# A change to a kernel

A Trainium2 kernel in raw Bass. Each change is traced through the code before it is run; then its result is given, and at the end why.

## The inputs

From the reference program:

~~~python
D_MODEL = 1024
BATCH = 1
SEQ = 512
DEPTH = 1
DEC_BATCH = 8
DEC_SEQ = 16
PAST_LEN = 256
CHUNK = 64
N_META = 16
META_CHUNK = -1
Q_BLOCK = 128
D_CONV = D_MODEL
CONV_W = 3
N_HEADS = 8
D_QK = 64
D_V = 2 * D_QK
D_ATTN = N_HEADS * D_V
PROJ_SIZES = (D_CONV, D_CONV, D_CONV, N_HEADS * 2 * D_QK, N_HEADS * 2 * D_QK, D_ATTN, D_MODEL, D_MODEL)
PROJ_SPLITS = (D_CONV, 2 * D_CONV, 3 * D_CONV, 3 * D_CONV + N_HEADS * 2 * D_QK, 3 * D_CONV + N_HEADS * 4 * D_QK, 3 * D_CONV + N_HEADS * 4 * D_QK + D_ATTN, 3 * D_CONV + N_HEADS * 4 * D_QK + D_ATTN + D_MODEL)
D_PROJ = 3 * D_CONV + N_HEADS * 4 * D_QK + D_ATTN + 2 * D_MODEL
N_GROUPS = 4
EXP_PER_GROUP = 8
N_EXPERTS = N_GROUPS * EXP_PER_GROUP
TOP_K_INNER = 2
D_EXPERT = D_MODEL // 4
ALPHA = (2.0 * DEPTH) ** 0.25
BETA = (8.0 * DEPTH) ** -0.25
LN_EPS = 1e-5
RMS_EPS = 1e-5
kernel_name = 'hybrid_conv_diffattn_hmoe_stream_step'
_drawn_inputs = setup_inputs
def setup_inputs(seed: int = 0) -> dict:
    key = jax.random.key(seed)
    ks = jax.random.split(key, 24)
    nrm = jax.random.normal
    f32 = jnp.float32
    return {
        'x_prompt': nrm(ks[0], (BATCH, SEQ, D_MODEL), f32),
        'x_sample': nrm(ks[1], (DEC_BATCH, DEC_SEQ, D_MODEL), f32),
        'cache_k': nrm(ks[2], (DEPTH, DEC_BATCH, N_META + PAST_LEN, N_HEADS, 2 * D_QK), f32),
        'cache_v': nrm(ks[3], (DEPTH, DEC_BATCH, N_META + PAST_LEN, N_HEADS, D_V), f32),
        'state_conv': nrm(ks[4], (DEPTH, DEC_BATCH, CONV_W - 1, D_CONV), f32),
        'meta_tokens': nrm(ks[5], (N_META, D_MODEL), f32),
        'w_in': nrm(ks[6], (DEPTH, D_MODEL, D_PROJ), f32) * D_MODEL ** -0.5,
        'conv_w': nrm(ks[7], (DEPTH, CONV_W, D_CONV), f32) * CONV_W ** -0.5,
        'lambda_qk': nrm(ks[8], (DEPTH, 4, D_QK), f32) * 0.1,
        'subln_g': 1.0 + 0.02 * nrm(ks[9], (DEPTH, D_V), f32),
        'w_branch': nrm(ks[10], (DEPTH, 2, D_CONV, D_MODEL), f32) * D_CONV ** -0.5,
        'w_out': nrm(ks[11], (DEPTH, D_MODEL, D_MODEL), f32) * (D_MODEL ** -0.5 * BETA),
        'ln1_g': 1.0 + 0.02 * nrm(ks[12], (DEPTH, D_MODEL), f32),
        'ln1_b': 0.02 * nrm(ks[13], (DEPTH, D_MODEL), f32),
        'w_group': nrm(ks[14], (DEPTH, D_MODEL, N_GROUPS), f32) * D_MODEL ** -0.5,
        'b_group': 0.01 * nrm(ks[15], (DEPTH, N_GROUPS), f32),
        'w_router': nrm(ks[16], (DEPTH, D_MODEL, N_EXPERTS), f32) * D_MODEL ** -0.5,
        'b_router': 0.01 * nrm(ks[17], (DEPTH, N_EXPERTS), f32),
        'w_gate_up': nrm(ks[18], (DEPTH, N_EXPERTS, D_MODEL, 2 * D_EXPERT), f32) * D_MODEL ** -0.5,
        'w_down': nrm(ks[19], (DEPTH, N_EXPERTS, D_EXPERT, D_MODEL), f32) * (D_EXPERT ** -0.5 * BETA),
        'ln2_g': 1.0 + 0.02 * nrm(ks[20], (DEPTH, D_MODEL), f32),
        'ln2_b': 0.02 * nrm(ks[21], (DEPTH, D_MODEL), f32),
    }
def setup_inputs(seed=0):
    import zlib
    import numpy as np
    out = dict(_drawn_inputs(seed))
    spreads = {}
    factors = {'subln_g': 6.148, 'b_group': 174.034, 'b_router': 8.0, 'ln2_g': 25.573, 'ln2_b': 23.831}
    for name, (base, spread) in spreads.items():
        noise = np.random.default_rng([zlib.crc32(name.encode()), seed]).standard_normal(out[name].shape)
        drawn = base * np.exp(spread * noise) if base else spread * noise
        out[name] = jnp.asarray(drawn.astype(out[name].dtype))
    for name, factor in factors.items():
        out[name] = (out[name] * factor).astype(out[name].dtype)
    return out
~~~

## The kernel

This version passes the check below. Parts that the changes do not touch are left out, as marked.

~~~python
from contextlib import ExitStack
import concourse.bass as bass
import numpy as np
from concourse import mybir
F32 = mybir.dt.float32
F32R = mybir.dt.float32r
U32 = mybir.dt.uint32
I32 = mybir.dt.int32
ALU = mybir.AluOpType
ACT = mybir.ActivationFunctionType
AX = mybir.AxisListType
P = 128
D = 1024
KT = D // P
META, SEQ, STREAMS, NEW, PAST = 16, 512, 8, 16, 256
SAMPLE = STREAMS * NEW
T = META + SEQ + SAMPLE
TOK = SEQ + SAMPLE
HALF = T // 2
TB = TOK // P
# ... lines 21 to 24 left out
OWN = 2
# ... lines 26 to 29 left out
MASKED = -1e30
EXPERTS, PER_GROUP, GROUPS = 32, 8, 4
DE = 256
SPARE = (2 * TOK) // (P + 1)
BLOCKS = EXPERTS + SPARE
# ... lines 35 to 37 left out
UNITS = ["h", "cg", "bg", "gc", "ga", "k", "v", "q"]
NU = len(UNITS)
C_ID, C_SPREAD, C_MASK, C_UPPER = 0, 128, 384, 640
C_GROUP, C_EXPERT, C_BLOCK, C_FIRST, C_SIGN, C_TOKEN, C_COLUMN = 768, 800, 832, 848, 880, 881, 892
# ... lines 42 to 61 left out
def wait(eng, sem, value):
    if not isinstance(value, int) or value > 0:
        eng.wait_ge(sem, value)
def slab(nc, ctx, name, floats):
    base = (nc.sbuf_base + 31) // 32 * 32
    ctx.enter_context(nc.sbuf_tensor(name, [P, floats], F32))
    return lambda name, shape, dt, at: nc.alloc_sbuf_tensor_at(name, shape, dt, offset=base + 4 * at)
def project_and_attend(nc, d, keep):
    with ExitStack() as ctx:
        sb = lambda name, shape, dt=F32: ctx.enter_context(nc.sbuf_tensor(name, shape, dt))
        pb = lambda name, shape: ctx.enter_context(nc.psum_tensor(name, shape, F32))
        sem = lambda name: ctx.enter_context(nc.semaphore(name))
        yc, ya, const = keep["yc"], keep["ya"], keep["const"]
# ... lines 75 to 83 left out
        at = (OWN + 1) * (STREAMS * P + P)
# ... lines 85 to 121 left out
        s = {n: sem("a_" + n) for n in names}
        x_in = [sem("a_x_in0"), sem("a_x_in1")]
        w_in_sem = [sem("a_w_in0"), sem("a_w_in1")]
        gate_stored = [sem("a_gate_stored0"), sem("a_gate_stored1")]
        gate_in = [sem("a_gate_in0"), sem("a_gate_in1")]
        evicted = [sem("a_evicted0"), sem("a_evicted1")]
# ... lines 128 to 150 left out
        def columns(u, half):
            first, w = (0, HALF) if UNITS[u] in ("h", "cg", "k", "v") else (META, TOK // 2)
# ... lines 153 to 156 left out
        def _(sp):
            sp.dma_start(const[:], d["const"][:, 0:C_COLUMN]).then_inc(s["const_in"], 16)
            sp.dma_start(meta_rows, d["meta_tokens"]).then_inc(s["meta_in"], 16)
            for b in range(TB):
# ... lines 161 to 163 left out
                if b == 0:
                    sp.dma_start(state_rows, d["state_conv"][0].rearrange("s j d -> (s j) d")).then_inc(s["state_in"], 16)
                    sp.dma_start(lam_in[:], d["lambda_qk"].rearrange("l a b -> l (a b)").to_broadcast((P, 256))).then_inc(s["lam_in_sem"], 16)
# ... lines 167 to 211 left out
        def _(pe):
            pe.wait_ge(s["const_in"], 16)
            for f in range(2 * TB + 2):
                b, half = divmod(f, 2)
                rows, w = (x_rows[b % 2], P) if b < TB else (meta_rows, META)
# ... lines 217 to 380 left out
        def _(act):
            act.wait_ge(s["lam_sums"], 1)
            act.activation(lam[:, 2:4], lam[:, 0:2], ACT.Exp).then_inc(s["lam_exp"], 1)
            for f in range(2 * TB + 2):
                b, half = divmod(f, 2)
                w, at = (P, META + P * b) if b < TB else (META, 0)
                bank = (bank_t, bank_o)[f % 2][:].rearrange("p (k c) -> p k c", k=4)
                act.wait_ge(s["turned"], f + 1)
                act.copy(x_hi[:, 4 * half:4 * half + 4, at:at + w], bank[:, :, 0:w]).then_inc(s["turned_hi"], 1)
# ... lines 390 to 443 left out
            def take_output(i, n, first, w):
                act.wait_ge(s["o_full"], fill_o(i, n) + 1)
                act.copy(ya[:, bass.ds(i - 1, 1), first:first + w].rearrange("p a t -> p (a t)"), bank_o[:, 0:w])
                act.activation(square[:, first:first + w], bank_o[:, 0:w], ACT.Square).then_inc(s["o_free"], 1)
            def take_rows(i, n):
                if n == 0:
                    wait(act, s["kv_stored"], 96 * i)
                rows = (k_rows, v_rows)[n]
                act.wait_ge(s["t_full"], rows_t(i, n) + 1)
                act.copy(rows[:, 0:QB, :], bank_t[:].rearrange("p (t c) -> p t c", c=P)).then_inc(s["t_free"], 1)
                act.wait_ge(s["r_full"], 2 * i + n + 1)
                act.copy(rows[:, 4, :], bank_r[:, 0:P])
                act.copy(rows[0:META, 5, :], bank_r[0:META, P:2 * P]).then_inc(s["r_free"], 1)
                act.wait_ge(s["t_free"], rows_t(i, n) + 1)
                act.wait_ge(s["r_free"], 2 * i + n + 1)
                for which in ("kv"[n],):
                    out = d["new_" + which + "_prompt"][0, 0, :, bass.ds(i, 1), :].rearrange("t a c -> t (a c)")
                    act.dma_start(out[0:META, :], rows[0:META, 5, :]).then_inc(s["kv_stored"], 16)
                    act.dma_start(out[META:META + SEQ, :].rearrange("(b p) c -> p b c", p=P), rows[:, 0:QB, :]).then_inc(s["kv_stored"], 16)
                    out = d["new_" + which + "_sample"][0, :, :, bass.ds(i, 1), :].rearrange("s q a c -> (s q) (a c)")
                    act.dma_start(out, rows[:, 4, :]).then_inc(s["kv_stored"], 16)
# ... lines 465 to 543 left out
        def _(v):
# ... lines 545 to 556 left out
            v.sem_inc(s["lam_sums"], 1)
# ... lines 558 to 564 left out
            for f in range(2 * TB + 2):
                b, half = divmod(f, 2)
                w, at = (P, META + P * b) if b < TB else (META, 0)
                bank = (bank_t, bank_o)[f % 2][:].rearrange("p (k c) -> p k c", k=4)
                v.wait_ge(s["turned_hi"], f + 1)
                v.tensor_tensor(x_lo[:, 4 * half:4 * half + 4, at:at + w], bank[:, :, 0:w],
                                x_hi[:, 4 * half:4 * half + 4, at:at + w].bitcast(F32), ALU.subtract).then_inc(s["turned_lo"], 1)
            v.drain()
            v.sem_inc(s["o_free"], 1)
            v.wait_ge(s["taps_in"], 16 * KT)
            v.wait_ge(s["hist_done"], 1)
            def split(i, u, pair=None):
                n = NU * i + u if pair is None else 2 * pair + u
                v.wait_ge(s["split_hi"], n + 1)
                v.tensor_tensor(w_lo[:, u % 2], w_raw[:, u % 2], w_hi[:, u % 2].bitcast(F32), ALU.subtract).then_inc(s["split_lo"], 1)
            def evict_cg(i):
                n = NU * i + 1
                for half in range(2):
# ... lines 583 to 585 left out
                    v.tensor_tensor(u_buf[:, lo:hi], bank_u[half][:, 0:HALF], h_buf[:, lo:hi], ALU.mult).then_inc(evicted[half], 1)
# ... lines 587 to 603 left out
            def evict_bg(i):
                n = NU * i + 2
                for half in range(2):
                    w = TOK // 2
                    v.wait_ge(s["half_done"], 2 * n + half + 1)
                    v.tensor_tensor(yc[:, bass.ds(i, 1), w * half:w * (half + 1)].rearrange("p a t -> p (a t)"),
                                    bank_u[half][:, 0:w], conv[:, w * half:w * (half + 1)], ALU.mult).then_inc(evicted[half], 1)
# ... lines 611 to 614 left out
            def maximum(i, n, w):
                for m in range(2):
# ... lines 617 to 626 left out
                    v.tensor_scalar(neg_max[:, m:m + 1], neg_max[:, m:m + 1], -SCALE, None, ALU.mult).then_inc(max_ready[m], 1)
            def spread_rows(i):
# ... lines 629 to 635 left out
                v.sem_inc(s["spread_ready"], 1)
# ... lines 637 to 642 left out
            def combine_maps(i, b):
# ... lines 644 to 651 left out
                v.scalar_tensor_tensor(mix[:, b % 2, 0:w], prob[:, 1, 0:w], inv[:, 2:3], mix[:, b % 2, 0:w], ALU.mult, ALU.add).then_inc(s["mix_ready"], 1)
# ... lines 653 to 660 left out
            def split_conv():
                for k in range(KT):
                    v.wait_ge(s["yc_hi_done"], k + 1)
                    v.tensor_tensor(x_lo[:, k, 0:TOK], yc[:, k], x_hi[:, k, 0:TOK].bitcast(F32), ALU.subtract).then_inc(s["yc_lo_done"], 1)
            def split_head(k):
                v.wait_ge(s["ya_hi_done"], k + 1)
                v.tensor_tensor(ya_lo[:, k], ya[:, k], ya_hi[:, k].bitcast(F32), ALU.subtract).then_inc(s["ya_lo_done"], 1)
            def evict_branch(br, m, par):
                n = BRANCH[br] + m
                v.wait_ge(s["gate_ready"], KT * br + m + 1)
                for half in range(2):
                    cols = slice(TOK // 2 * half, TOK // 2 * (half + 1))
                    v.wait_ge(s["half_done"], 2 * n + half + 1)
                    to = one(yc, m, cols) if br == 0 else gated[:, cols]
                    v.tensor_tensor(to, bank_u[half][:, 0:TOK // 2], gate[:, par, cols], ALU.mult).then_inc(evicted[half], 1)
            def lay_out_q(i):
                for half in range(2):
                    v.wait_ge(evicted[half], NU * i + 8)
                for m in range(2):
                    r = slice(64 * m, 64 * m + 64)
# ... lines 681 to 721 left out
            def second_branch(q, par, end):
# ... lines 723 to 729 left out
                v.tensor_tensor(one(yc, m), gated, one(yc, m), ALU.add).then_inc(s["merged_done"], 1)
                v.wait_ge(s["merged_hi"], m + 1)
                v.tensor_tensor(one(x_lo, m), one(yc, m), one(x_hi, m).bitcast(F32), ALU.subtract)
# ... lines 733 to 739 left out
def moments(v, pre, stats, mv, scratch, steps):
# ... lines 741 to 745 left out
    v.tensor_scalar(scratch[:, 2:3], mv[:, 0:1], -1.0, None, ALU.mult).then_inc(steps[0], 1)
def scale_shift(v, out, centered_rows, scratch, gain, shift, n, steps):
    v.wait_ge(steps[1], n)
    v.reciprocal(scratch[:, 1:2], scratch[:, 0:1])
    v.drain()
    v.scalar_tensor_tensor(centered_rows, centered_rows, scratch[:, 1:2], gain, ALU.mult, ALU.mult)
    v.drain()
    return v.tensor_tensor(out, centered_rows, shift, ALU.add)
def route(nc, d, keep):
    with ExitStack() as ctx:
        sb = lambda name, shape, dt=F32: ctx.enter_context(nc.sbuf_tensor(name, shape, dt))
        pb = lambda name: ctx.enter_context(nc.psum_tensor(name, [P, 512], F32))
        sem = lambda name: ctx.enter_context(nc.semaphore("r_" + name))
        m_hi, m_lo, const, h = keep["x_hi"], keep["x_lo"], keep["const"], keep["h"]
        weights, eid = keep["weights"], keep["eid"]
        ident = const[:, C_ID:C_ID + P]
# ... lines 762 to 765 left out
        pre, hT = free[:, 0:2 * D].rearrange("p (b n) -> p b n", n=D), free[:, 2 * D:3 * D].rearrange("p (k c) -> p k c", k=KT)
        ln_g, ln_b = free[:, 3 * D:4 * D], free[:, 4 * D:5 * D]
        w_router, b_router = sb("w_router_sb", [P, KT, 36]), sb("b_router_sb", [P, 36])
        stats, mv, scratch, eps = sb("stats", [P, 12]), sb("mv", [P, 2]), sb("scratch1", [P, 4]), sb("eps1", [P, 1])
        logits = sb("logits", [P, TB, 36])
        group8, top8, idx8 = sb("group8", [P, TB, 8]), sb("top8", [P, TB, 8]), sb("idx8", [P, TB, 8], U32)
        pick_f = sb("pick_f", [P, 4, TB])
        masked, offm = sb("masked", [P, TB, EXPERTS]), sb("offm", [P, TB, EXPERTS])
        first, second, both = (sb(n, [P, TB, EXPERTS]) for n in ("first", "second", "both"))
        shifted, expd = sb("shifted", [P, TB, 8]), sb("expd", [P, TB, 8])
        soft = sb("soft", [P, 6, TB])
        ones, zeros = sb("ones1", [P, P]), sb("zeros1", [P, EXPERTS])
# ... lines 778 to 783 stand in the diff
        over = sb("over", [P, TB, EXPERTS])
        ahead = sb("ahead", [P, TB + 1, EXPERTS])
        choice_f, above = sb("choice_f", [P, BLOCKS]), sb("above", [P, BLOCKS])
        choice, token = keep["choice"], keep["token"]
        slot_f = sb("slot_f", [P, 2, TB])
# ... lines 789 to 799 stand in the diff
        def _(sp):
            for k in range(KT):
                if k >= 2:
                    sp.wait_ge(split_lo, k - 1)
                    sp.dma_start(w_raw[:, k % 2], d["w_out"][0, P * k:P * (k + 1), :]).then_inc(w_loaded[k % 2], 16)
                if 2 <= k < 4:
                    sp.dma_start(x_rows[:, k - 2], d["x_prompt"][0, P * (k - 2):P * (k - 1), :]).then_inc(x_loaded[k - 2], 16)
                if k == 3:
                    sp.dma_start(column[:], d["const"][:, C_COLUMN:C_END]).then_inc(small_in, 16)
                    sp.dma_start(ln_g, d["ln1_g"].to_broadcast((P, D))).then_inc(small_in, 16)
                    sp.dma_start(ln_b, d["ln1_b"].to_broadcast((P, D))).then_inc(small_in, 16)
                    sp.dma_start(b_router[:, 0:4], d["b_group"].to_broadcast((P, 4))).then_inc(small_in, 16)
                    sp.dma_start(b_router[:, 4:36], d["b_router"].to_broadcast((P, 32))).then_inc(small_in, 16)
                    sp.dma_start(w_router[:, :, 0:4], d["w_group"][0].rearrange("(k p) n -> p k n", p=P)).then_inc(small_in, 16)
                    sp.dma_start(w_router[:, :, 4:36], d["w_router"][0].rearrange("(k p) n -> p k n", p=P)).then_inc(small_in, 16)
# ... lines 815 to 827 left out
            sp.wait_ge(out_done, TB)
# ... lines 829 to 833 left out
        def _(pe):
            def out_rows(b):
                wait(pe, taken, b - 1)
                for k in range(KT):
                    pe.wait_ge(split_lo, k + 1)
                    rows = slice(P * b, P * (b + 1))
                    for strip in range(2):
                        out, cols = bank[b % 2][strip][:], slice(512 * strip, 512 * (strip + 1))
                        pe.matmul(out, m_hi[:, k, rows], w_hi[:, k, cols], start=(k == 0), stop=False)
                        pe.matmul(out, m_hi[:, k, rows], w_lo[:, k, cols], start=False, stop=False)
                        last = pe.matmul(out, m_lo[:, k, rows], w_hi[:, k, cols], start=False, stop=(k == KT - 1))
                last.then_inc(out_done, 1)
            def router(b):
# ... lines 847 to 849 left out
                    last = pe.transpose(bank_h[k // 4][:, P * (k % 4):P * (k % 4 + 1)], h[:, b, P * k:P * (k + 1)], ident)
                    if k % 4 == 3:
                        last.then_inc(h_turned, 1)
                pe.wait_ge(h_taken, 2 * b + 2)
# ... lines 854 to 867 stand in the diff
            last = pe.matmul(bank_c[:, 256:256 + EXPERTS * TB], ones[:], flat, start=True, stop=True)
# ... lines 869 to 874 stand in the diff
        def _(act):
            for k in range(KT):
                act.wait_ge(w_loaded[k % 2], 16 * (k // 2 + 1))
                act.copy(w_hi[:, k], w_raw[:, k % 2]).then_inc(split_hi, 1)
            act.wait_ge(consts_done, 1)
            for b in range(TB):
                center(act, pre[:, b % 2, :], pre[:, b % 2, :], mv, scratch, eps, b + 1, (var_ready, root_done))
                for half in range(2):
                    act.wait_ge(h_turned, 2 * b + half + 1)
                    wait(act, logits_done, b)
                    act.copy(hT[:, 4 * half:4 * half + 4, :], bank_h[half][:].rearrange("p (k c) -> p k c", k=4)).then_inc(h_taken, 1)
            up_raw, down_raw, (up_hi, _), (down_hi, _) = keep["up_raw"][0], keep["down_raw"][0], keep["up_parts"], keep["down_parts"]
            act.wait_ge(out_done, TB)
            act.wait_ge(keep["up_in"][0], 16)
            for x in range(4):
                act.copy(up_hi[:, 2 * x:2 * x + 2, :], up_raw[:, 2 * x:2 * x + 2, :]).then_inc(keep["up_hi_done"], 1)
# ... lines 891 to 900 stand in the diff
                g.wait_ge(keep["up_hi_done"], x + 1)
                g.tensor_tensor(up_lo[:, t, :], keep["up_raw"][0][:, t, :], up_hi[:, t, :].bitcast(F32), ALU.subtract).then_inc(keep["up_lo_done"], 1)
# ... lines 903 to 908 stand in the diff
            v.memset(zeros[:], 0.0)
# ... lines 910 to 915 stand in the diff
            v.wait_ge(small_in, SMALL)
            for b in range(TB):
                v.wait_ge(out_done, b + 1)
                v.wait_ge(x_loaded[b % 2], 16 * (b // 2 + 1))
                p = pre[:, b % 2, :]
                for strip in range(2):
                    cols = slice(512 * strip, 512 * (strip + 1))
                    last = v.scalar_tensor_tensor(p[:, cols], x_rows[:, b % 2, cols], ALPHA, bank[b % 2][strip][:], ALU.mult, ALU.add)
                last.then_inc(taken, 1)
# ... lines 925 to 978 stand in the diff
            v.tensor_copy(ahead[:, 1:TB + 1, :], bank_c[:, 256:256 + EXPERTS * TB].rearrange("p (b e) -> p b e", b=TB))
            v.drain()
            for b in range(1, TB):
# ... lines 982 to 993 stand in the diff
            v.drain()
            v.scalar_tensor_tensor(tmp, starts, float(EXPERTS - 1), const[:, C_EXPERT:C_EXPERT + EXPERTS], ALU.add, ALU.subtract)
            v.tensor_scalar(offm[:], over[:], float(P), float(P), ALU.is_ge, ALU.mult)
            v.drain()
            v.tensor_tensor(offm[:], offm[:], per_expert[:, 2:3, :].to_broadcast((P, TB, EXPERTS)), ALU.mult)
            v.tensor_tensor(over[:], over[:], const[:, C_FIRST:C_FIRST + EXPERTS].rearrange("p (a e) -> p a e", a=1).to_broadcast((P, TB, EXPERTS)), ALU.add)
            v.drain()
            v.tensor_tensor(offm[:], offm[:], over[:], ALU.add)
            v.drain()
            for n, hot in enumerate((first, second)):
                v.tensor_tensor(masked[:], hot[:], offm[:], ALU.mult)
                v.drain()
                v.tensor_reduce(slot_f[:, n, :], masked[:], AX.X, ALU.add)
                v.drain()
            all_slots = slot_f[:].rearrange("p n b -> p (n b)")
            v.tensor_scalar(block_f[:], all_slots, 1.0 / P, -(P - 1) / 2 / P, ALU.mult, ALU.add)
            v.drain()
            for shift in (ROUND, -ROUND):
                v.tensor_scalar(block_f[:], block_f[:], shift, None, ALU.add)
# ... lines 1013 to 1022 stand in the diff
            v.tensor_reduce(eid_f[:, 0:SPARE], compare[:], AX.X, ALU.add)
            v.drain()
            v.tensor_scalar(eid_f[:, 0:SPARE], eid_f[:, 0:SPARE], float(EXPERTS - 1), None, ALU.min)
            v.tensor_copy(eid_f[:, SPARE:SPARE + 1], per_expert[0:1, 3, EXPERTS - 1:EXPERTS])
            v.drain()
            v.tensor_copy(eid[:], eid_f[:])
            v.wait_ge(table_done, 1)
            v.tensor_scalar(above[:], bank_h[0][:, 0:BLOCKS], 0.0, float(NONE), ALU.is_equal, ALU.mult)
            v.drain()
            v.scalar_tensor_tensor(choice_f[:], bank_h[0][:, 0:BLOCKS], -1.0, above[:], ALU.add, ALU.add)
            v.drain()
            v.tensor_copy(choice[:], choice_f[:])
            v.tensor_scalar(above[:], choice_f[:], float(TOK), -float(TOK), ALU.is_ge, ALU.mult)
            v.drain()
            v.tensor_tensor(choice_f[:], choice_f[:], above[:], ALU.add)
            v.drain()
            v.tensor_copy(token[:], choice_f[:])
def run_experts(nc, d, keep):
    with ExitStack() as ctx:
        sb = lambda name, shape, dt=F32: ctx.enter_context(nc.sbuf_tensor(name, shape, dt))
        pb = lambda name: ctx.enter_context(nc.psum_tensor(name, [P, 512], F32))
        sem = lambda name: ctx.enter_context(nc.semaphore("e_" + name))
        const, eid = keep["const"], keep["eid"]
        ident = const[:, C_ID:C_ID + P]
        up_raw, down_raw, (up_hi, up_lo), (down_hi, down_lo) = keep["up_raw"], keep["down_raw"], keep["up_parts"], keep["down_parts"]
        rows, y_rows = keep["rows"], keep["y_rows"]
# ... lines 1049 to 1052 left out
        bank_g = [pb("bank_g0"), pb("bank_g1")]
        bank_x = [pb("bank_x0"), pb("bank_x1")]
        bank_a = pb("bank_a")
        bank_d = [pb("bank_d0"), pb("bank_d1")]
        two = lambda n: [sem(n + "0"), sem(n + "1")]
# ... lines 1058 to 1066 stand in the diff
            j = j0
            while j < j1 and (j < 3 or j == j0):
                body(j, j // 2, j % 2, j == j0, j == j1 - 1)
                j += 1
            pairs = (j1 - 1 - j) // 2
# ... lines 1072 to 1076 left out
        def all_blocks(eng, stretch):
            stretch(0, EXPERTS)
            spare = eng.value_load(eid[0:1, SPARE:SPARE + 1], min_val=0, max_val=SPARE)
            with eng.If(spare > 0):
                stretch(EXPERTS, BLOCKS)
        @block.sync
        def _(sp):
            def body(j, n, par, first, last):
                if not isinstance(j, int) and keep["spare"]:
                    e = sp.value_load(eid[0:1, bass.ds(j - EXPERTS, 1)], min_val=0, max_val=EXPERTS - 1)
                elif keep["spare"]:
                    e = sp.value_load(eid[0:1, j - EXPERTS:j - EXPERTS + 1], min_val=0, max_val=EXPERTS - 1)
# ... lines 1089 to 1096 left out
                wait(sp, down_lo_done, 2 * j - 2)
                sp.dma_start(down_raw[par][:], down).then_inc(down_in[par], 16)
            def stretch(j0, j1):
                keep["spare"] = j0 > 0
                run(sp, body, j0, j1)
# ... lines 1102 to 1108 stand in the diff
                                     in_offset=bass.IndirectOffsetOnAxis(ap=token[:, j:j + 1], axis=0),
                                     bounds_check=TOK - 1, oob_is_err=False).then_inc(rows_in[j % 2], 16)
            def scatter(j):
                g.wait_ge(y_left, j + 1)
                g.wait_ge(y_right, j + 1)
# ... lines 1114 to 1129 left out
        def _(pe):
            def turn_rows(j, n, par):
                pe.wait_ge(rows_in[par], 16 * (n + 1))
                for half in range(2):
                    wait(pe, x_lo_done, 2 * j - 1 + half)
                    for k in range(4):
                        kk = 4 * half + k
                        last = pe.transpose(bank_x[half][:, P * k:P * (k + 1)], rows[:, par, P * kk:P * (kk + 1)], ident)
                    last.then_inc(x_turned, 1)
            def gate_up(j, par):
                pe.wait_ge(x_lo_done, 2 * j + 2)
                wait(pe, act_done, j - 1)
                for k in range(KT):
# ... lines 1143 to 1147 left out
                    if k % 2 == 1:
                        last.then_inc(up_used, 1)
# ... lines 1150 to 1155 left out
            def down(j, par):
# ... lines 1157 to 1159 left out
                for k in range(2):
                    pe.wait_ge(down_lo_done, 2 * j + k + 1)
                    for strip in range(2):
                        cols = slice(512 * strip, 512 * (strip + 1))
# ... lines 1164 to 1166 left out
                    last.then_inc(down_used, 1)
            def body(j, n, par, first, last):
# ... lines 1169 to 1171 left out
                if not first:
# ... lines 1173 to 1180 left out
        def _(act):
            def split_up(j, n, par):
                act.wait_ge(up_in[par], 16 * (n + 1))
                for x in range(4):
                    wait(act, up_used, 4 * j - 3 + x)
                    act.copy(up_hi[:, 2 * x:2 * x + 2, :], up_raw[par][:, 2 * x:2 * x + 2, :]).then_inc(up_hi_done, 1)
            def split_down(j, n, par):
                act.wait_ge(down_in[par], 16 * (n + 1))
                for x in range(2):
                    wait(act, down_used, 2 * j - 3 + x)
                    act.copy(down_hi[:, par, x, :], down_raw[par][:, x, :]).then_inc(down_hi_done, 1)
            def take_rows(j, par):
                for half in range(2):
                    act.wait_ge(x_turned, 2 * j + half + 1)
                    act.copy(xT_hi[:, par, 4 * half:4 * half + 4, :], bank_x[half][:].rearrange("p (k c) -> p k c", k=4)).then_inc(x_hi_done, 1)
            def store(j, par, n):
                act.wait_ge(down_used, 2 * j + 2)
                wait(act, y_stored[par], 16 * n)
                act.copy(y_rows[:, par, 0:512], bank_d[0][:]).then_inc(y_left, 1)
            def body(j, n, par, first, last):
# ... lines 1201 to 1206 left out
                act.wait_ge(up_used, 4 * j + 4)
                wait(act, act_done, j)
                act.activation(silu[:], bank_g[par][:, 0:DE], ACT.Silu).then_inc(silu_done, 1)
                if not first:
# ... lines 1211 to 1214 left out
                if j0 > 0:
                    split_up(j0, j0 // 2, 0)
                take_rows(j0, 0)
                run(act, body, j0, j1)
                store(j1 - 1, (j1 - 1) % 2, (j1 - 1) // 2)
# ... lines 1220 to 1226 stand in the diff
                    s = slice(2 * x, 2 * x + 2)
                    v.tensor_tensor(up_lo[:, s, :], up_raw[par][:, s, :], up_hi[:, s, :].bitcast(F32), ALU.subtract).then_inc(up_lo_done, 1)
            def take_rows(j, par):
                for half in range(2):
                    v.wait_ge(x_hi_done, 2 * j + half + 1)
                    s = slice(4 * half, 4 * half + 4)
                    v.tensor_tensor(xT_lo[:, par, s, :], bank_x[half][:].rearrange("p (k c) -> p k c", k=4), xT_hi[:, par, s, :].bitcast(F32),
                                    ALU.subtract).then_inc(x_lo_done, 1)
            def store(j, par, n):
                v.wait_ge(down_used, 2 * j + 2)
                wait(v, y_stored[par], 16 * n)
                v.tensor_copy(y_rows[:, par, 512:D], bank_d[1][:]).then_inc(y_right, 1)
            def body(j, n, par, first, last):
                if not last:
                    take_rows(j + 1, 1 - par)
                for x in range(0 if isinstance(j, int) and j == 0 else 2):
                    v.wait_ge(down_hi_done, 2 * j + x + 1)
                    v.tensor_tensor(down_lo[:, par, x, :], down_raw[par][:, x, :], down_hi[:, par, x, :].bitcast(F32), ALU.subtract).then_inc(down_lo_done, 1)
# ... lines 1245 to 1248 left out
                v.tensor_tensor(act_rows[:], silu[:], bank_g[par][:, DE:2 * DE], ALU.mult).then_inc(act_done, 1)
                if not first:
                    store(j - 1, 1 - par, n if par else n - 1)
                v.wait_ge(a_hi_done, j + 1)
                v.tensor_tensor(aT_lo[:], bank_a[:, 0:2 * P].rearrange("p (k c) -> p k c", k=2), aT_hi[:].bitcast(F32), ALU.subtract).then_inc(a_lo_done, 1)
# ... lines 1254 to 1260 left out
def combine(nc, d, keep):
    with ExitStack() as ctx:
        sb = lambda name, shape, dt=F32: ctx.enter_context(nc.sbuf_tensor(name, shape, dt))
        sem = lambda name: ctx.enter_context(nc.semaphore("c_" + name))
        h, weights, const = keep["h"], keep["weights"], keep["const"]
        ident = const[:, C_ID:C_ID + P]
# ... lines 1267 to 1272 left out
        picked_in = [[sem(f"picked_in{b}{n}") for n in range(2)] for b in range(TB)]
        small_in, summed, var_ready, centered, scaled, y_ready, y_stored, consts_done, diag_ready = (sem(n) for n in (
            "small_in", "summed", "var_ready", "centered", "scaled", "y_ready", "y_stored", "consts_done", "diag_ready"))
        block = ctx.enter_context(nc.Block())
        @block.sync
        def _(sp):
            for b in range(TB):
                for n in range(2):
                    sp.dma_start(picked[:, b, n, :], d["y_choice"][TOK * n + P * b:TOK * n + P * (b + 1), :]).then_inc(picked_in[b][n], 16)
                if b == 0:
                    sp.dma_start(ln_g[:], d["ln2_g"].to_broadcast((P, D))).then_inc(small_in, 16)
                    sp.dma_start(ln_b[:], d["ln2_b"].to_broadcast((P, D))).then_inc(small_in, 16)
# ... lines 1285 to 1290 left out
        def _(pe):
            strips = [slice(512 * x, 512 * (x + 1)) for x in range(2)]
# ... lines 1293 to 1295 left out
            pe.wait_ge(consts_done, 1)
# ... lines 1297 to 1309 left out
        def _(act):
            act.wait_ge(consts_done, 1)
# ... lines 1312 to 1315 left out
        def _(g):
            g.wait_ge(small_in, 32)
            for b in range(TB - 1):
                y = picked[:, b, 0, :]
                g.wait_ge(scaled, b + 1)
                g.tensor_tensor(y, y, ln_b[:], ALU.add).then_inc(y_ready, 1)
        @block.vector
        def _(v):
            def sums(b):
                y = bank_y[b % 4][:]
                v.wait_ge(summed, b + 1)
                if b >= BY_PE:
                    y = picked[:, b, 0, :]
                    v.scalar_tensor_tensor(y, h[:, b, :], ALPHA, bank_y[b % 4][:], ALU.mult, ALU.add)
                    v.drain()
                moments(v, y, stats[:, b, :], mv[:, b, :], scratch[:, b, :], (var_ready, centered))
            def finish(b):
                y = picked[:, b, 0, :]
                v.wait_ge(centered, b + 1)
                v.reciprocal(scratch[:, b, 1:2], scratch[:, b, 0:1])
# ... lines 1336 to 1339 left out
                else:
                    v.drain()
                    v.wait_ge(y_ready, TB - 1)
                    v.tensor_tensor(y, y, ln_b[:], ALU.add).then_inc(y_ready, 1)
            v.memset(eps[:], EPS)
            v.tensor_scalar(diag_alpha[:], ident, ALPHA, None, ALU.mult).then_inc(consts_done, 1)
# ... lines 1346 to 1355 left out
def program(nc, d):
    with ExitStack() as ctx:
        sb = lambda name, shape, dt=F32: ctx.enter_context(nc.sbuf_tensor(name, shape, dt))
        x_place = slab(nc, ctx, "x_slab", 2 * KT * T)
        x_hi, x_lo = x_place("x_hi", [P, KT, T], F32R, 0), x_place("x_lo", [P, KT, T], F32R, KT * T)
        keep = {"x_hi": x_hi, "x_lo": x_lo, "const": sb("const_sb", [P, C_COLUMN]), "yc": sb("yc", [P, KT, TOK]), "ya": sb("ya", [P, KT, TOK]),
                "weights": sb("weights", [P, 2, TB]), "eid": sb("eid", [1, SPARE + 1], I32),
                "choice": sb("choice", [P, BLOCKS], U32), "token": sb("token", [P, BLOCKS], U32)}
# ... lines 1364 to 1367 left out
        sem = lambda name: ctx.enter_context(nc.semaphore(name))
        keep["w_out_raw"] = sb("w_out_raw", [P, 2, D])
        for name in ("w_out_in", "up_in", "down_in"):
            keep[name] = [sem(name + "0"), sem(name + "1")]
        for name in ("up_hi_done", "up_lo_done", "down_hi_done", "down_lo_done"):
            keep[name] = sem(name)
# ... lines 1374 to 1405 left out
~~~

## The check

Each version is built for the chip and then run in the instruction-level simulator with its race detector on. The run must end, and the outputs must be finite and agree with the reference within bounds. A version can fail by a data race, a semaphore race, a deadlock, NaN or inf, wrong values, a read of memory that it has not written, or a refusal by the build. The simulator fills memory that was never written with NaN and refuses most reads of bytes that still belong to an earlier tile. The race detector takes semaphore waits and drains, with what follows from them, as order. Queue order serves between TensorE's matmuls and transposes, except in the row-tile case below; on another engine it does not order a compute instruction's write after an earlier compute instruction's read, whatever the distance. It also counts as data races, when nothing orders them, two engines on one PSUM bank and 32-partition quadrant, reads included; two matmuls from different row tiles of one tiling mode into one bank and quadrant; and two Pool instructions in which different Q7 cores both read or both write the same 16 partitions, the cores being counted from each operand's start partition. A wait on an engine's compute instruction covers its earlier compute instructions. Most reads of SBUF or PSUM bytes last written under another tensor's name are refused, padding included.

## Change 1, to the kernel above

~~~diff
--- before.py
+++ after.py
@@ -778,6 +778,7 @@
         per_expert = sb("per_expert", [P, 6, EXPERTS])
         compare = sb("compare", [1, SPARE, EXPERTS])
         eid_f = sb("eid_f", [1, SPARE + 1])
+        above_count = sb("above_count", [P, EXPERTS, TB - 1])
         column, choice_id = sb("column", [P, P]), sb("choice_id", [P, 2 * TB])
         place, of_block = sb("place", [P, 2 * TB, P]), sb("of_block", [P, 2 * TB, BLOCKS])
         place_f, block_f = sb("place_f", [P, 2 * TB]), sb("block_f", [P, 2 * TB])
@@ -789,11 +790,12 @@
         bank = [[pb(f"rbank{a}{b}") for b in range(2)] for a in range(2)]
         bank_h = [pb("bank_h0"), pb("bank_h1")]
         bank_l, bank_c = pb("bank_l"), pb("bank_c")
+        tile_logits = lambda b, n: (bank_l[:, 64 * b:64 * (b + n)] if b + n < TB else bank_c[:, 448:512]).rearrange("p (b c) -> p b c", b=n)
         w_loaded = keep["w_out_in"]
         x_loaded, h_stored = ([sem(f"{n}{x}") for x in range(2)] for n in ("x_loaded", "h_stored"))
         small_in, split_hi, split_lo, out_done, taken = (sem(n) for n in ("small_in", "split_hi", "split_lo", "out_done", "taken"))
         var_ready, root_done, h_ready, h_turned, h_taken, logits_done = (sem(n) for n in ("var_ready", "root_done", "h_ready", "h_turned", "h_taken", "logits_done"))
-        shifted_ready, exp_ready, both_ready, counted, placed, table_done, consts_done = (sem(n) for n in ("shifted_ready", "exp_ready", "both_ready", "counted", "placed", "table_done", "consts_done"))
+        shifted_ready, exp_ready, both_ready, counted, slots_ready, placed, blocks_placed, table_done, consts_done = (sem(n) for n in ("shifted_ready", "exp_ready", "both_ready", "counted", "slots_ready", "placed", "blocks_placed", "table_done", "consts_done"))
         block = ctx.enter_context(nc.Block())
         SMALL = 16 * 7
         @block.sync
@@ -854,14 +856,14 @@
                 if b == 0:
                     pe.wait_ge(small_in, SMALL)
                 for k in range(KT):
-                    last = pe.matmul(bank_l[:, 64 * b:64 * b + 36], hT[:, k, :], w_router[:, k, :], start=(k == 0), stop=(k == KT - 1))
+                    last = pe.matmul(tile_logits(b, 1)[:, 0, 0:36], hT[:, k, :], w_router[:, k, :], start=(k == 0), stop=(k == KT - 1))
                 last.then_inc(logits_done, 1)
             for b in range(TB + 1):
                 if b < TB:
                     out_rows(b)
                 if b > 0:
                     router(b - 1)
-            pe.wait_ge(both_ready, 1)
+            pe.wait_ge(both_ready, 2)
             pe.wait_ge(consts_done, 1)
             flat = both[:].rearrange("p b e -> p (b e)")
             pe.matmul(bank_c[:, 0:EXPERTS * TB], const[:, C_UPPER:C_UPPER + P], flat, start=True, stop=True)
@@ -869,6 +871,7 @@
             last.then_inc(counted, 1)
             for c in range(2 * TB):
                 pe.wait_ge(placed, c + 1)
+                pe.wait_ge(blocks_placed, c + 1)
                 last = pe.matmul(bank_h[0][:, 0:BLOCKS], place[:, c, :], of_block[:, c, :], start=(c == 0), stop=(c == 2 * TB - 1))
             last.then_inc(table_done, 1)
         @block.scalar
@@ -891,10 +894,12 @@
             act.wait_ge(keep["down_in"][0], 16)
             for x in range(2):
                 act.copy(down_hi[:, 0, x, :], down_raw[:, x, :]).then_inc(keep["down_hi_done"], 1)
-            act.wait_ge(shifted_ready, 1)
+            act.wait_ge(shifted_ready, 2)
             act.activation(expd[:], shifted[:], ACT.Exp).then_inc(exp_ready, 1)
         @block.gpsimd
         def _(g):
+            g.wait_ge(out_done, TB)
+            g.memset(keep["rows"][:], 0.0)
             (up_hi, up_lo), (down_hi, down_lo) = keep["up_parts"], keep["down_parts"]
             for x in range(4):
                 t = slice(2 * x, 2 * x + 2)
@@ -903,6 +908,10 @@
             for x in range(2):
                 g.wait_ge(keep["down_hi_done"], x + 1)
                 g.tensor_tensor(down_lo[:, 0, x, :], keep["down_raw"][0][:, x, :], down_hi[:, 0, x, :].bitcast(F32), ALU.subtract).then_inc(keep["down_lo_done"], 1)
+            g.wait_ge(slots_ready, 1)
+            for c in range(2 * TB):
+                g.tensor_scalar(of_block[:, c, :], column[:, 0:BLOCKS], block_f[:, c:c + 1], choice_id[:, c:c + 1],
+                                ALU.is_equal, ALU.mult).then_inc(blocks_placed, 1)
         @block.vector
         def _(v):
             v.memset(ones[:], 1.0)
@@ -910,6 +919,7 @@
             v.memset(eps[:], EPS).then_inc(consts_done, 1)
             v.tensor_scalar(choice_id[:], const[:, C_TOKEN:C_TOKEN + 2 * TB], 1.0, None, ALU.add)
             v.memset(group8[:], MASKED)
+            v.memset(shifted[:, :, 5:8], 0.0)
             for k in range(KT):
                 v.wait_ge(split_hi, k + 1)
                 v.tensor_tensor(w_lo[:, k], w_raw[:, k % 2], w_hi[:, k].bitcast(F32), ALU.subtract).then_inc(split_lo, 1)
@@ -925,54 +935,48 @@
                 v.drain()
                 moments(v, p, stats, mv[:], scratch, (var_ready, root_done))
                 scale_shift(v, h[:, b, :], p, scratch, ln_g, ln_b, b + 1, (var_ready, root_done)).then_inc(h_ready, 1)
-            v.wait_ge(logits_done, TB)
-            v.tensor_tensor(logits[:], bank_l[:, 0:64 * TB].rearrange("p (b c) -> p b c", b=TB)[:, :, 0:36],
-                            b_router[:].rearrange("p (a c) -> p a c", a=1).to_broadcast((P, TB, 36)), ALU.add)
-            v.drain()
-            v.tensor_copy(group8[:, :, 0:GROUPS], logits[:, :, 0:GROUPS])
-            v.drain()
-            for b in range(TB):
-                v.max(top8[:, b, :], group8[:, b, :])
-            v.drain()
-            for b in range(TB):
-                v.max_index(idx8[:, b, :], top8[:, b, :], group8[:, b, :])
-            v.drain()
-            v.tensor_copy(pick_f[:, 0, :], idx8[:, :, 0])
-            v.tensor_tensor(shifted[:, :, 0:GROUPS], logits[:, :, 0:GROUPS], top8[:, :, 0:1].to_broadcast((P, TB, GROUPS)), ALU.subtract)
-            v.drain()
-            for b in range(TB):
-                v.tensor_scalar(masked[:, b, :], const[:, C_GROUP:C_GROUP + EXPERTS], pick_f[:, 0, b:b + 1], None, ALU.is_equal)
-            v.drain()
-            v.tensor_scalar(offm[:], masked[:], -MASKED, MASKED, ALU.mult, ALU.add)
-            v.tensor_tensor(masked[:], masked[:], logits[:, :, GROUPS:GROUPS + EXPERTS], ALU.mult)
-            v.drain()
-            v.tensor_tensor(masked[:], masked[:], offm[:], ALU.add)
-            v.drain()
-            for b in range(TB):
-                v.max(top8[:, b, :], masked[:, b, :])
-            v.drain()
-            for b in range(TB):
-                v.max_index(idx8[:, b, :], top8[:, b, :], masked[:, b, :])
-            v.drain()
-            v.tensor_copy(pick_f[:, 1, :], idx8[:, :, 0])
-            v.tensor_copy(pick_f[:, 2, :], idx8[:, :, 1])
-            v.memset(shifted[:, :, 5:8], 0.0)
-            v.tensor_tensor(shifted[:, :, 4:5], top8[:, :, 1:2], top8[:, :, 0:1], ALU.subtract).then_inc(shifted_ready, 1)
-            v.drain()
-            for n, hot in enumerate((first, second)):
-                for b in range(TB):
-                    v.tensor_scalar(hot[:, b, :], const[:, C_EXPERT:C_EXPERT + EXPERTS], pick_f[:, 1 + n, b:b + 1], None, ALU.is_equal)
-            v.drain()
-            v.tensor_tensor(both[:], first[:], second[:], ALU.add).then_inc(both_ready, 1)
-            v.wait_ge(exp_ready, 1)
-            v.tensor_reduce(soft[:, 0, :], expd[:, :, 0:GROUPS], AX.X, ALU.add)
-            v.tensor_scalar(soft[:, 1, :], expd[:, :, 4], 1.0, None, ALU.add)
-            v.drain()
-            v.tensor_tensor(soft[:, 2, :], soft[:, 0, :], soft[:, 1, :], ALU.mult)
-            v.drain()
-            v.reciprocal(weights[:, 0, :], soft[:, 2, :])
-            v.drain()
-            v.tensor_tensor(weights[:, 1, :], weights[:, 0, :], expd[:, :, 4], ALU.mult)
+            def pick(b0, b1):
+                n, at = b1 - b0, slice(b0, b1)
+                v.wait_ge(logits_done, b1)
+                v.tensor_tensor(logits[:, at, :], tile_logits(b0, n)[:, :, 0:36],
+                                b_router[:].rearrange("p (a c) -> p a c", a=1).to_broadcast((P, n, 36)), ALU.add)
+                v.drain()
+                v.tensor_copy(group8[:, at, 0:GROUPS], logits[:, at, 0:GROUPS])
+                v.drain()
+                for b in range(b0, b1):
+                    v.max(top8[:, b, :], group8[:, b, :])
+                v.drain()
+                for b in range(b0, b1):
+                    v.max_index(idx8[:, b, :], top8[:, b, :], group8[:, b, :])
+                v.drain()
+                v.tensor_copy(pick_f[:, 0, at], idx8[:, at, 0])
+                v.tensor_tensor(shifted[:, at, 0:GROUPS], logits[:, at, 0:GROUPS], top8[:, at, 0:1].to_broadcast((P, n, GROUPS)), ALU.subtract)
+                v.drain()
+                for b in range(b0, b1):
+                    v.tensor_scalar(masked[:, b, :], const[:, C_GROUP:C_GROUP + EXPERTS], pick_f[:, 0, b:b + 1], None, ALU.is_equal)
+                v.drain()
+                v.tensor_scalar(offm[:, at, :], masked[:, at, :], -MASKED, MASKED, ALU.mult, ALU.add)
+                v.tensor_tensor(masked[:, at, :], masked[:, at, :], logits[:, at, GROUPS:GROUPS + EXPERTS], ALU.mult)
+                v.drain()
+                v.tensor_tensor(masked[:, at, :], masked[:, at, :], offm[:, at, :], ALU.add)
+                v.drain()
+                for b in range(b0, b1):
+                    v.max(top8[:, b, :], masked[:, b, :])
+                v.drain()
+                for b in range(b0, b1):
+                    v.max_index(idx8[:, b, :], top8[:, b, :], masked[:, b, :])
+                v.drain()
+                v.tensor_copy(pick_f[:, 1, at], idx8[:, at, 0])
+                v.tensor_copy(pick_f[:, 2, at], idx8[:, at, 1])
+                v.drain()
+                for x, hot in enumerate((first, second)):
+                    for b in range(b0, b1):
+                        v.tensor_scalar(hot[:, b, :], const[:, C_EXPERT:C_EXPERT + EXPERTS], pick_f[:, 1 + x, b:b + 1], None, ALU.is_equal)
+                v.drain()
+                v.tensor_tensor(both[:, at, :], first[:, at, :], second[:, at, :], ALU.add).then_inc(both_ready, 1)
+                v.tensor_tensor(shifted[:, at, 4:5], top8[:, at, 1:2], top8[:, at, 0:1], ALU.subtract).then_inc(shifted_ready, 1)
+            pick(0, TB - 1)
+            pick(TB - 1, TB)
             v.wait_ge(counted, 1)
             n_blocks, tmp, ends, starts = (per_expert[:, x, :] for x in range(1, 5))
             v.memset(ahead[:, 0, :], 0.0)
@@ -982,12 +986,12 @@
                 v.tensor_tensor(ahead[:, b + 1, :], ahead[:, b + 1, :], ahead[:, b, :], ALU.add)
                 v.drain()
             counts = ahead[:, TB, :]
-            v.tensor_scalar(n_blocks, counts, float(P), None, ALU.is_gt)
+            v.tensor_tensor(above_count[:], counts.rearrange("p (a e) -> p e a", a=1).to_broadcast((P, EXPERTS, TB - 1)),
+                            const[:, C_FIRST + 1:C_FIRST + TB].rearrange("p (a x) -> p a x", a=1).to_broadcast((P, EXPERTS, TB - 1)), ALU.is_gt)
             v.tensor_tensor(over[:], bank_c[:, 0:EXPERTS * TB].rearrange("p (b e) -> p b e", b=TB), ahead[:, 0:TB, :], ALU.add)
             v.drain()
-            for x in range(2, TB):
-                v.scalar_tensor_tensor(n_blocks, counts, float(P * x), n_blocks, ALU.is_gt, ALU.add)
-                v.drain()
+            v.tensor_reduce(n_blocks, above_count[:], AX.X, ALU.add)
+            v.drain()
             v.tensor_tensor_scan(ends, n_blocks, zeros[:], 0.0, ALU.add, ALU.add)
             v.drain()
             v.tensor_tensor(starts, ends, n_blocks, ALU.subtract)
@@ -1013,10 +1017,18 @@
                 v.drain()
             v.scalar_tensor_tensor(place_f[:], block_f[:], -float(P), all_slots, ALU.mult, ALU.add)
             v.drain()
+            v.sem_inc(slots_ready, 1)
             for c in range(2 * TB):
-                v.tensor_scalar(place[:, c, :], column[:], place_f[:, c:c + 1], None, ALU.is_equal)
-                v.tensor_scalar(of_block[:, c, :], column[:, 0:BLOCKS], block_f[:, c:c + 1], choice_id[:, c:c + 1],
-                                ALU.is_equal, ALU.mult).then_inc(placed, 1)
+                v.tensor_scalar(place[:, c, :], column[:], place_f[:, c:c + 1], None, ALU.is_equal).then_inc(placed, 1)
+            v.wait_ge(exp_ready, 1)
+            v.tensor_reduce(soft[:, 0, :], expd[:, :, 0:GROUPS], AX.X, ALU.add)
+            v.tensor_scalar(soft[:, 1, :], expd[:, :, 4], 1.0, None, ALU.add)
+            v.drain()
+            v.tensor_tensor(soft[:, 2, :], soft[:, 0, :], soft[:, 1, :], ALU.mult)
+            v.drain()
+            v.reciprocal(weights[:, 0, :], soft[:, 2, :])
+            v.drain()
+            v.tensor_tensor(weights[:, 1, :], weights[:, 0, :], expd[:, :, 4], ALU.mult)
             v.tensor_tensor(compare[:], per_expert[0:1, 3:4, :].to_broadcast((1, SPARE, EXPERTS)),
                             const[0:1, C_BLOCK:C_BLOCK + SPARE].rearrange("p (j a) -> p j a", a=1).to_broadcast((1, SPARE, EXPERTS)), ALU.is_le)
             v.drain()
@@ -1058,9 +1070,9 @@
         rows_in, y_stored = two("rows_in"), two("y_stored")
         up_in, down_in, up_hi_done, up_lo_done, down_hi_done, down_lo_done = (
             keep[n] for n in ("up_in", "down_in", "up_hi_done", "up_lo_done", "down_hi_done", "down_lo_done"))
-        (rows_clear, up_used, down_used, x_turned, x_hi_done, x_lo_done,
+        (up_used, down_used, x_turned, x_hi_done, x_lo_done,
          silu_done, act_done, a_turned, a_hi_done, a_lo_done, y_left, y_right) = (sem(n) for n in (
-             "rows_clear", "up_used", "down_used", "x_turned",
+             "up_used", "down_used", "x_turned",
              "x_hi_done", "x_lo_done", "silu_done", "act_done", "a_turned", "a_hi_done", "a_lo_done", "y_left", "y_right"))
         block = ctx.enter_context(nc.Block())
         def run(eng, body, j0, j1):
@@ -1102,7 +1114,6 @@
             all_blocks(sp, stretch)
         @block.gpsimd
         def _(g):
-            g.wait_ge(rows_clear, 1)
             def gather(j):
                 wait(g, x_turned, 2 * (j - 1))
                 g.indirect_dma_start(out=rows[:, j % 2, :], out_offset=None, in_=d["h_rows"],
@@ -1220,7 +1231,6 @@
             all_blocks(act, stretch)
         @block.vector
         def _(v):
-            v.memset(rows[:], 0.0).then_inc(rows_clear, 1)
             def split_up(j, par):
                 for x in range(4):
                     v.wait_ge(up_hi_done, 4 * j + x + 1)
~~~

### Trace

1. The diff, hunk by hunk.
- H1: new SBUF tensor `above_count`, [128, 32, 4].
- H2: `tile_logits`; new semaphores `slots_ready`, `blocks_placed`.
- H3: router matmul output via `tile_logits(b, 1)`; PE waits `both_ready` 2.
- H4: table matmul also waits `blocks_placed`.
- H5: ACT waits `shifted_ready` 2; Pool memsets `keep["rows"]` after `out_done` TB.
- H6: `of_block` moves to Pool, behind `slots_ready`.
- H7: memset of `shifted[:, :, 5:8]` moves to the top of the vector stream.
- H8: routing becomes `pick(0, 4)`, `pick(4, 5)`; the softmax block leaves.
- H9: `n_blocks` from `above_count` and a reduce.
- H10: `slots_ready` raised; `placed` moves onto `place`; softmax block lands here.
- H11 to H13: `rows_clear`, its wait and the vector memset of `rows` are removed.

2. Numbers. TOK = 640, TB = 5, SPARE = 1280 // 129 = 9, BLOCKS = 41. `above_count` adds 512 bytes per partition, a small growth.

3. `tile_logits`, call by call. The test is `b + n < TB`.
- PE, n = 1: b = 0 gives `bank_l[:, 0:64]`, b = 2 gives 128:192, b = 3 gives 192:256 (4 < 5), b = 4 gives `bank_c[:, 448:512]`.
- Vector: `tile_logits(0, 4)` gives `bank_l[:, 0:256]` as [128, 4, 64]; `tile_logits(4, 1)` gives `bank_c[:, 448:512]` as [128, 1, 64].
Reader and writer agree, and only the written columns 0:36 of each piece are read.

4. Do two engines meet on `bank_l`? `pick(0, 4)` waits `logits_done` 4, raised by the last matmul of router(3). Router(4) writes `bank_c`, so no TensorE write to `bank_l` follows. The bank belongs to the vector engine from there.

5. Do two engines meet on `bank_c`? `pick(4, 5)` reads 448:484 after `logits_done` 5. The counting matmuls write 0:160 and 256:416 after `pe.wait_ge(both_ready, 2)`. The second increment sits on the `both` add of `pick(4, 5)`, several drains after the read. Their `start=True` clears written-bits, not data, by the Trainium skill, "PSUM — Partial Sum Buffer", and the logits are consumed by then. The later vector reads follow `v.wait_ge(counted, 1)`. Ordered throughout.

6. `pick` hazards. Each dependent pair has a drain. The two picks use disjoint `at` slices of `logits`, `group8`, `top8`, `idx8`, `pick_f`, `masked`, `offm`. The final subtract reads `top8[:, at]`, written three drains earlier. `both_ready` and `shifted_ready` reach 2 from one engine, in order. The Exp reads all of `shifted`: columns 0:4 and 4 from both picks, 5:8 from the early memset, covered because the wait on the later vector instruction covers earlier ones.

7. `n_blocks`. The old sum counts `counts > 128x` for x = 1..4. The new one compares with `const[:, C_FIRST + 1:C_FIRST + 5]`. The builder of `const` is left out. Its use pins it down: a slot is `over + C_FIRST[e]`, split as block = slot / 128 and place = slot − 128·block, the first blocks are experts 0..31, and overflow adds 128·(starts + 31 − e), giving 128·(31 + starts) + rank only if C_FIRST[e] = 128e. So the thresholds are 128, 256, 384, 512, on every partition as the per-partition `over` add requires. A count is at most 640, since `first` and `second` differ per token. The rearrange "p (a e) -> p e a" gives [128, 32, 1], broadcast to 4. A drain precedes the reduce and another precedes the scan. The values match.

8. `of_block` on Pool. `slots_ready` follows `v.drain()`, which covers `block_f` and `choice_id`; `column` is covered by the vector wait on `small_in`. All operands are in SBUF and start at partition 0, so core k keeps partitions 16k..16k+15 in each of the ten instructions. The vector engine reads `column` meanwhile, read against read in SBUF. No printed later vector line writes `block_f`. PE waits `placed` and `blocks_placed` for c = 0 (1, 1), c = 5 (6, 6), c = 9 (10, 10), and both reach 10. Is `is_equal` then `mult` with two pointer scalars accepted on Pool? The scalars share fp32; on the opcode pair the Trainium skill does not say, so a build refusal stays open.

9. Wait cycles. Pool: `out_done` 5, `up_hi_done`, `down_hi_done`, `slots_ready`. ACT raises the hi counts before waiting `shifted_ready`. Vector: `counted`, then `slots_ready`, `exp_ready`, `table_done`. `slots_ready` precedes both later waits, and of the vector engine's later work PE needs only it, through Pool's `blocks_placed`, and `placed`. No cycle forms.

10. Moved softmax. It follows `exp_ready`, has its drains, and `weights[:, 1, :]` is followed by the `compare` op and a drain. `soft` is untouched elsewhere in the printed lines, and `expd` is written only by ScalarE's Exp, which raises `exp_ready`.

11. The Pool memset of `rows`, against earlier users. `keep["rows"]` must exist before `route`; its allocation (lines 1364 to 1367, 1374 to 1405) is left out. If it overlays `m_hi`/`m_lo`, the last readers are the `out_rows` matmuls, covered by `g.wait_ge(out_done, TB)`, the same wait ACT uses before writing `up_hi`. If it overlaid `free`, `x_rows` or `h`, still live after `out_done` 5, it would race; the printed lines do not show that.

12. The memset's neighbours. It carries no increment. The next Pool instruction writes `up_lo`, a different tensor, and the memset reads nothing. Both write partitions 0..127 with the same core assignment, so the different-core rule is not met.

13. The removed wait. `g.wait_ge(rows_clear, 1)` ordered the clear before `gather(0)`, a DMA write into `rows[:, 0, :]`, and before PE's transposes of rows skipped by the bounds check. Queue order alone would not order memset and DMA. A chain exists in printed lines: PE waits `blocks_placed`, raised by later Pool instructions, which covers the memset; the vector engine waits `table_done` and then writes `token`. The gather reads `token` with its `rows_clear` wait gone, so it rests on the boundary between the two `nc.Block()` contexts. If the boundary orders engines, as is likely, it orders `token` and `rows` too. Correction to note: `rows_clear` did cover `token` for Pool specifically, so the boundary is now the only cover.

14. Weighing. No printed line gives a certain fault. The riskiest new access is the Pool memset of `keep["rows"]`, closed backward by `g.wait_ge(out_done, TB)` and forward by `pe.wait_ge(blocks_placed, c + 1)` with the block end. Possible faults, in order met: a refusal of the Pool `tensor_scalar`, then a race on an unseen overlay of `rows`. The forecast is a pass.

Verdict before the run: it passes the check (chance of passing: 66 in 100).

### Result

The version passed the check.

## Why change 1 passed

A near version failed with a data race:

~~~text
PsumBankConflict: PSUM bank conflict (core 0): PE WRITE(bank_l) and the earlier DVE READ(bank_l) both use PSUM bank 6, partitions 0-31, and nothing orders them: the earlier instruction is DVE instruction #845 and engine PE is only synchronized with DVE instructions through #844.
Prior Instruction I-4393 : DVE TensorTensor wait:S[r_logits_done]>=4 out=[dt.float32@logits_set:[[180, 128], [1, 144]]] in=[dt.float32@bank_l_set:[[512, 128], [64, 4], [1, 36]], dt.float32@b_router_sb_set:[[36, 128], [0, 4], [1, 36]]] op=AluOpType.add 
[cut]
~~~

From that version to this one:

~~~diff
--- before.py
+++ after.py
@@ -791,4 +791,5 @@
         bank_h = [pb("bank_h0"), pb("bank_h1")]
         bank_l, bank_c = pb("bank_l"), pb("bank_c")
+        tile_logits = lambda b, n: (bank_l[:, 64 * b:64 * (b + n)] if b + n < TB else bank_c[:, 448:512]).rearrange("p (b c) -> p b c", b=n)
         w_loaded = keep["w_out_in"]
         x_loaded, h_stored = ([sem(f"{n}{x}") for x in range(2)] for n in ("x_loaded", "h_stored"))
@@ -856,5 +857,5 @@
                     pe.wait_ge(small_in, SMALL)
                 for k in range(KT):
-                    last = pe.matmul(bank_l[:, 64 * b:64 * b + 36], hT[:, k, :], w_router[:, k, :], start=(k == 0), stop=(k == KT - 1))
+                    last = pe.matmul(tile_logits(b, 1)[:, 0, 0:36], hT[:, k, :], w_router[:, k, :], start=(k == 0), stop=(k == KT - 1))
                 last.then_inc(logits_done, 1)
             for b in range(TB + 1):
@@ -938,5 +939,5 @@
                 n, at = b1 - b0, slice(b0, b1)
                 v.wait_ge(logits_done, b1)
-                v.tensor_tensor(logits[:, at, :], bank_l[:, 64 * b0:64 * b1].rearrange("p (b c) -> p b c", b=n)[:, :, 0:36],
+                v.tensor_tensor(logits[:, at, :], tile_logits(b0, n)[:, :, 0:36],
                                 b_router[:].rearrange("p (a c) -> p a c", a=1).to_broadcast((P, n, 36)), ALU.add)
                 v.drain()
~~~

The most fragile place is the new split into `pick(0, TB - 1)` and `pick(TB - 1, TB)`. With TB = 5, the first pick reads four logit tiles from PSUM after `v.wait_ge(logits_done, b1)` at 4, while TensorE still has router(4) to run. The line that keeps this right is `tile_logits`: for `b + n < TB` false it returns `bank_c[:, 448:512]`, so router(4) writes another bank and `bank_l` gets no TensorE write after `logits_done` reaches 4.

In the near version router(4) wrote `bank_l[:, 256:292]`. The message names the read, I-4393 with `r_logits_done>=4` and pattern `[64, 4], [1, 36]`, columns 0:228; the write is named only as PE WRITE(bank_l); with count 4 already reached, the only printed matmuls still to write that bank are those of router(4). The columns are disjoint, yet PE is synchronized with DVE through #844 and the read is #845. The rule is in the message and in the Trainium skill, "PSUM — Partial Sum Buffer": two engines on one bank and quadrant collide whatever the addresses, with an error status and wrong reads on trn2 (not run on a chip here). The same matmul line stood in the kernel before the change, where the only read of `bank_l` came after `v.wait_ge(logits_done, TB)`.

`bank_c` stays ordered: its read follows `logits_done` 5, and the counting matmuls follow `pe.wait_ge(both_ready, 2)`.

The trace in hindsight. Steps 3 to 5 decided it: router(4) goes to `bank_c`, and `pe.wait_ge(both_ready, 2)` holds the counting matmuls. Step 6 is wrong on two details that did not affect the verdict. The final subtract reads `top8` four drains after its write, not three. Not every dependent pair has a drain: `masked` is overwritten right after the `offm` instruction reads it, with no drain between, as in the kernel before the change, which also passed. Step 7 inferred the `C_FIRST` values from their use, the builder of `const` being left out; step 11 rested on the unseen allocation of `rows`; step 13 rested on the block boundary ordering engines. The pass settles, for the build and simulator only, that the Pool `tensor_scalar` of step 8 is accepted, that the thresholds give matching outputs, and that the `rows` memset and the gather raise no race. Step 14 ranked the memset as riskiest; the near version failed at the `bank_l` read of step 4.

To carry over. When a PSUM read is moved to an earlier semaphore count so that it overlaps the remaining matmuls, check which bank and quadrant those matmuls write; disjoint columns of one bank do not separate two engines.
